# A change to a kernel

A Trainium2 kernel in raw Bass. Each change is traced through the code before it is run; then its result is given, and at the end why.

## The inputs

From the reference program:

~~~python
D_MODEL = 2048
BATCH = 1
SEQ = 256
DEPTH = 2
N_MIXERS = 3
EPS = 1e-6
Q_BLOCK = 128
MLSTM_HEADS = 8
MLSTM_DV = D_MODEL // MLSTM_HEADS
MLSTM_DQK = MLSTM_DV // 2
MLSTM_CHUNK = 128
MLSTM_CONV = 3
MLSTM_QK_CH = 2 * MLSTM_HEADS * MLSTM_DQK
MLSTM_COLS = MLSTM_QK_CH + 2 * MLSTM_HEADS * MLSTM_DV + 4 * MLSTM_HEADS
MLA_HEADS = D_MODEL // 128
MLA_NOPE = 128
MLA_ROPE = 64
MLA_DV = 128
MLA_KV_RANK = 512
ROPE_BASE = 10000.0
MLA_COLS = MLA_HEADS * (MLA_NOPE + MLA_ROPE) + MLA_KV_RANK + MLA_ROPE
DIL_GROUPS = ((128, 1), (512, 4), (2048, 16))
DIL_HEADS = D_MODEL // 256
DIL_DH = 128
DIL_COLS = len(DIL_GROUPS) * 3 * DIL_HEADS * DIL_DH
N_EXPERTS = 16
N_GROUPS = 4
EXPERTS_PER_GROUP = N_EXPERTS // N_GROUPS
TOP_K = 2
D_EXPERT = D_MODEL // 4
kernel_name = "hybrid_mlstm_mla_dilated_moe_encoder"
~~~

The reference program's inputs, by name, type and shape:

~~~text
x: float32 [1, 256, 2048]
norm_mix: float32 [2, 2048]
norm_ffn: float32 [2, 2048]
a_w_in: float32 [1, 2048, 6176]
a_conv_w: float32 [1, 3, 2048]
a_gate_b: float32 [1, 32]
a_out_norm: float32 [1, 2048]
a_w_out: float32 [1, 2048, 2048]
b_w_in: float32 [1, 2048, 3648]
b_kv_norm: float32 [1, 512]
b_w_ukv: float32 [1, 512, 4096]
b_q_norm: float32 [1, 192]
b_k_norm: float32 [1, 192]
b_w_out: float32 [1, 2048, 2048]
c_w_in: float32 [0, 2048, 9216]
c_q_norm: float32 [0, 3, 128]
c_k_norm: float32 [0, 3, 128]
c_w_out: float32 [0, 1024, 2048]
router_w: float32 [2048, 16]
router_b: float32 [16]
moe_w_gate: float32 [2, 16, 2048, 512]
moe_w_up: float32 [2, 16, 2048, 512]
moe_w_down: float32 [2, 16, 512, 2048]
~~~

## The kernel

This version passes the check below. Parts that the changes do not touch are left out, as marked.

~~~python
import concourse.bass as bass
from concourse import mybir
from contextlib import ExitStack
P = 128
D = 2048
SEQ = 256
NT = SEQ // P
DC = D // P
EPS = 1e-6
UNIT_K = 4
UNIT_C = 512
RING = 8
# ... lines 13 to 27 left out
N_EXP = 16
# ... lines 29 to 32 left out
PAIRS = N_EXP // 2
SLOTS = 64
EXTRA = SEQ // SLOTS - 1
OVER_PAIRS = EXTRA * (N_EXP // 2)
PAIR_UNITS = 24
LAYER_PAIRS = PAIRS + OVER_PAIRS
LAYER_GATHERS = LAYER_PAIRS + 1
MIDDLE = PAIRS - 2
C_ID = 0
C_TRI = 128
C_ONE = 256
C_IOTA = 384
C_MASK = 640
C_LT = 896
C_COS = 912
C_SIN = C_COS + 2 * ROPE
C_ALL = C_SIN + 2 * ROPE
MASKED = 1e30
TINY = 1.1754944e-38
V_MIX = 0
V_FFN = 32
V_CONV = 64
V_KV = 112
V_ROWS = 116
V_OUT = 116
V_ALL = 132
U_QK = 0
U_V = U_QK + 16
U_O = U_V + 16
# ... lines 62 to 67 stand in the diff
U_BOUT = U_PAIRS + 5 * (HEADS_B // 2)
# ... lines 69 to 89 stand in the diff
        slots.append(s)
        turns.append(held[s])
    return slots, turns
PLACE, TURN = places()
S_CKV = U_MOE0
S_PAIRS = S_CKV + 4
S_BOUT = S_PAIRS + 5 * (HEADS_B // 2)
S_ALL = S_BOUT + 16
ROW = 40
NORMS = ("n0", "n2")
TURNS = ("h", "n2")
N2_BANKS = (0, 4, 6, 2)
OVER_PE = (("gathered", 4 * OVER_PAIRS + 4), ("a_turned", OVER_PAIRS), ("sel_turned", OVER_PAIRS), ("y_done", 3 * OVER_PAIRS),
           ("scattered", 8 * OVER_PAIRS))
OVER_ACT = (("sig", OVER_PAIRS), ("at_ready", OVER_PAIRS), ("y_ready", 4 * OVER_PAIRS))
OVER_DVE = (("sel_ready", OVER_PAIRS + 1), ("xg_ready", 4 * OVER_PAIRS + 4), ("a_ready", 2 * OVER_PAIRS),
            ("sct_ready", OVER_PAIRS), ("x_added", 8 * OVER_PAIRS), ("y_low", 4 * OVER_PAIRS))
def pair_turn(l, i):
    return LAYER_PAIRS * l + i + (OVER_PAIRS if i >= MIDDLE else 0)
def gather_turn(l, i):
    return LAYER_GATHERS * l + i + (OVER_PAIRS + 1 if i >= MIDDLE else 0)
OUT_BANKS = (((6, 7), (0, 1), (2, 3), (0, 1)), ((6, 7), (4, 5), (1, 3), (0, 2)))
HEAD_ORDER = ((0, 0), (0, 1), (0, 2), (1, 0), (1, 1), (1, 2), (0, 3), (1, 3),
              (2, 0), (2, 1), (2, 2), (2, 3), (3, 0), (3, 1), (3, 2), (3, 3))
OUT_ORDER = ((0, 0), (0, 1), (0, 2), (1, 0), (1, 1), (1, 2), (2, 0), (2, 1),
             (0, 3), (1, 3), (2, 2), (2, 3), (3, 0), (3, 1), (3, 2), (3, 3))
N_PAIR = HEADS_B // 2
class Chain:
    def __init__(self, eng, sem, base=0):
        self.eng, self.sem, self.base, self.n = eng, sem, base, 0
    def __call__(self, ins):
        self.n += 1
        ins.then_inc(self.sem, 1)
        self.eng.wait_ge(self.sem, self.base + self.n)
def trunk(nc, w, out):
# ... lines 125 to 131 left out
    with ctx:
# ... lines 133 to 135 left out
        def sem(name):
            if name not in sems:
                sems[name] = ctx.enter_context(nc.semaphore(name))
            return sems[name]
# ... lines 140 to 142 left out
        def at(name, offset, shape, dt=f32):
            return nc.alloc_sbuf_tensor_at(name, shape, dt, offset=offset)
        def sb(name, shape, dt=f32):
# ... lines 146 to 150 left out
            return at(name, offset, shape, dt)
        X = sb("X", [P, NT, D])
# ... lines 153 to 156 left out
        HI = [sb(f"HI{s}", [P, UNIT_K, UNIT_C], f32r) for s in range(2)]
        OV = [at(f"OV{s}", over_at + s * UNIT_K * UNIT_C * 4, [P, UNIT_K, UNIT_C]) for s in range(4)]
        OVER_DOUBLE = [at(f"OVD{s}", over_at + 2 * s * UNIT_K * UNIT_C * 4, [P, 2, UNIT_K, UNIT_C]) for s in range(2)]
        WIDE_DOUBLE = at("WIDED", over_at - 2 * UNIT_K * UNIT_C * 4, [P, 2, UNIT_K, UNIT_C])
        DOUBLE = {}
        ring, LO = [], []
        for s in range(RING):
            here = top[0]
            if s % 2 == 0:
                DOUBLE[s] = at(f"DOUBLE{s}", here, [P, 2, UNIT_K, UNIT_C])
            ring.append(sb(f"ring{s}", [P, UNIT_K, UNIT_C]))
            LO.append(at(f"LO{s}", here, [P, UNIT_K, UNIT_C], f32r))
        DOUBLE[RING + 2], DOUBLE[RING + 4], DOUBLE[RING + 6] = OVER_DOUBLE[1], WIDE_DOUBLE, OVER_DOUBLE[0]
        CON = sb("CON", [P, C_ALL])
# ... lines 171 to 183 left out
        SSB = sb("SSB", [P, NT, D // UNIT_C])
        TRI_R, ONE_R = (sb(f"{n}_R", [P, P], f32r) for n in ("TRI", "ONE"))
        PS = ctx.enter_context(nc.psum_tensor("PS", [P, 8, 512], f32))
        IDENT = CON[:, C_ID:C_ID + P]
        TRI = CON[:, C_TRI:C_TRI + P]
        ONES = CON[:, C_ONE:C_ONE + P]
        AREA_W = 13760
        area_at = top[0]
        AREA = sb("AREA", [P, AREA_W])
        WGP = [at(f"WG_{n}", area_at + 4 * a, [P, DC, P], f32r) for n, a in (("hi", 4096), ("lo", 6144))]
        WKRP = [at(f"WKR_{n}", area_at + 4 * a, [P, DC, ROPE], f32r) for n, a in (("hi", 10680), ("lo", 11704))]
        CKH = at("CKH", area_at + 4 * 11704, [P, RC, SEQ], f32r)
        CKL = at("CKL", area_at + 4 * 12728, [P, RC, SEQ], f32r)
        def carve(whole, limit, sizes):
            at_, views = 0, {}
            for name, shape in sizes:
# ... lines 200 to 202 left out
                v = whole[:, at_:at_ + n]
# ... lines 204 to 212 left out
        a_ = carve(AREA, AREA_W, [
            ("QKT", (DC, SEQ)), ("VA", (NT, HEADS_A, VW)), ("R", (SEQ,)), ("COLT", (8, ROW)), ("MP", (8,)),
            ("RSEL", (2, 2 * SEQ)), ("KW", (2, P)), ("CS", (2, VW)), ("Z", (2, SEQ)),
            ("NS", (4, VW)), ("DEN", (8,)), ("DT", (2, SEQ)), ("OGS", (NT, UNIT_C))])
        a_["WG"] = a_["RSEL"][:, 0, :].rearrange("p (c n) -> p c n", c=DC)
        a_["T"] = a_["OGS"]
        HTH = at("HTH", area_at, [P, DC, SEQ], f32r)
        HTL = at("HTL", area_at + 4 * DC * SEQ, [P, NT, HEADS_A // 2, 2 * VW], f32r)
        RS = [at(f"RS_{n}", area_at + 4 * (8808 + SEQ * 2 * n), [P, 2 * SEQ], f32r) for n in range(2)]
        XT0 = at("XT0", over_at, [P, DC, SEQ])
        a_.update(carve(XNF, 2 * D, [
            ("PAD", (2, SEQ + 2)), ("CT", (2, SEQ)), ("SGC", (2, SEQ)), ("LI", (SEQ,)),
            ("LF", (SEQ,)), ("T1", (SEQ,)), ("T2", (SEQ,)), ("B", (SEQ,)), ("RQ", (4, SEQ))]))
        b_ = carve(AREA, 11704, [
            ("OT", (DC, SEQ)), ("KVP", (2 * NT, UNIT_C)), ("QP", (NT, PAIR_Q)), ("QG", (DQ_B,)), ("KG", (DQ_B,)),
            ("KR", (NT, ROPE)), ("KRT", (NT, ROPE)), ("KRR", (NT, ROPE)), ("SS", (8,)), ("RT", (8,)), ("RN", (8,)),
            ("HB", (3072,))])
        b_.update(carve(AREA, DC * SEQ, [("CKV", (NT, RANK)), ("FREE", (DC, ROPE)), ("T", (2, 512)), ("JUNK", (RANK,))]))
        b_["WKR"] = AREA[:, 9656:10680].rearrange("p (c n) -> p c n", c=DC)
        b_["T4"] = AREA[:, 4608:6656].rearrange("p (a b) -> p a b", a=4)
        KRX = AREA[0:ROPE, 7424:7680]
        XNT = XNF.rearrange("p (n a b) -> p n a b", n=8, a=4)
        DIAG = a_["R"].rearrange("p (t c) -> p t c", t=NT)
        SQUARE = a_["QKT"].rearrange("p a b -> p (a b)")[:, 0:D]
        def gate_types(v, y):
            return v.rearrange("p c (y d h) -> p c y d h", y=2, d=2)[:, :, y, :, 0:HEADS_A]
        HB = [XNF[:, 0:3072], b_["HB"]]
        SQ = XNF[:, 3072:4096]
        m_ = carve(AREA, 9104, [
            ("XT", (DC, SEQ)), ("SEL", (2, P)), ("SELG", (2, P)), ("XG", (DC, P)), ("SIG", (F,)), ("A", (F,)),
            ("AT", (FC, P)), ("GP", (NT, 2)), ("GS", (1,)),
            ("SC", (NT, N_EXP)), ("SR", (NT, N_EXP)), ("GATE", (NT, N_EXP)),
# ... lines 245 to 250 stand in the diff
        XTF = (XT0, m_["XT"])
        def head_slots(v, g, cols):
            return v[:, :, :].rearrange("p (y s) n -> p s y n", y=2)[:, 2 * g:2 * g + 2, :, cols]
        def pair_slots(v):
            return v.rearrange("p (s y n) -> p s y n", s=2, y=2)
        rows_ = carve(AREA, AREA_W, [("ROWS", (P,)), ("ROWS2", (P,))])
        ROWS, ROWS2 = rows_["ROWS"], rows_["ROWS2"][0:16, :]
        def hb(p, at, shape):
            n = 1
            for s in shape:
                n *= s
            v = HB[p][:, at:at + n]
            if len(shape) == 2:
                v = v.rearrange("p (a b) -> p a b", a=shape[0])
            if len(shape) == 3:
                v = v.rearrange("p (a b c) -> p a b c", a=shape[0], b=shape[1])
            return v
        QN = [hb(0, 256 * p, (NT, NOPE)) for p in range(2)]
        KN = [hb(0, 512 + 256 * p, (NT, NOPE)) for p in range(2)]
        RQ_, RK_, ROT, ROS = (hb(0, 1024 + 256 * n, (NT, 2, ROPE)) for n in range(4))
        QKN = [hb(0, 2048 + 512 * p, (512,)) for p in range(2)]
        QKR = hb(1, 0, (512,))
        PR = [hb(1, 512 + 512 * p, (2, SEQ)) for p in range(2)]
        PT = [hb(1, 1536 + 512 * p, (2, SEQ)) for p in range(2)]
        def pair_sums(a, g):
            return SMA[:, a, :].rearrange("p (t h) -> p t h", t=NT)[:, :, 2 * g:2 * g + 2]
        def vec(at, n=1):
            return VEC[:, ds(at, n)]
        def vec4(at):
            return VEC[:, at:at + 4].unsqueeze(2).broadcast_to([P, 4, P])
        def ps4(bank):
            return PS[:, bank, :].rearrange("p (a b) -> p a b", a=4)
        def unit_arrived(eng, u):
            eng.wait_ge(sem(f"unit_loaded_{PLACE[u]}"), 16 * TURN[u])
        def flat(v):
            return v[:, :, :].rearrange("p k c -> p (k c)")
        def flat4(v):
            return v[:, :, :, :].rearrange("p h k c -> p (h k c)")
        def in_double(u):
            return DOUBLE[PLACE[u] // 2 * 2][:, PLACE[u] % 2, :, :]
        def gate_rows(layer):
            return (w[n][layer].rearrange("e (q p k) f -> e q p (k f)", p=P, k=2 * UNIT_K)
                    for n in ("moe_w_gate", "moe_w_up"))
        def down_rows(layer):
            return w["moe_w_down"][layer].rearrange("e (c p k) d -> e c p (k d)", p=P, k=2)
        def half(v, k):
            return v[:, UNIT_K * UNIT_C * k:UNIT_K * UNIT_C * (k + 1)]
        def expert_sources(wg, wu, wd, i):
            for q in range(2):
                for m in (wg, wu):
                    for e in range(2):
                        yield m[2 * i + e, q]
            for c in range(2):
                for e in range(2):
                    yield wd[2 * i + e, c]
        def stream(s):
            return s if s < S_CKV else s - S_CKV + U_CKV
        def width(s):
            return PAIR_Q if S_PAIRS <= s < S_BOUT and (s - S_PAIRS) % 5 < 4 else UNIT_C
        block = ctx.enter_context(nc.Block())
        @block.sync
        def _(sp):
# ... lines 313 to 319 stand in the diff
                sp.dma_start(flat(slot) if len(src.shape) == 2 else slot[:, :, 0:src.shape[-1]], src)\
                    .then_inc(sem(f"unit_loaded_{PLACE[u]}"), 16)
            def matrix(base, view, blocks, first_col):
                def body(i):
                    for n in range(8):
                        c = first_col + UNIT_C * (2 * i + n // 4)
                        unit(base + n, view[n % 4][:, :, ds(c, UNIT_C)], i)
                if base == 0:
                    body(0)
                    small_loads()
                    base, first_col, blocks = base + 8, first_col + 2 * UNIT_C, blocks - 2
                if blocks == 2:
                    body(0)
                else:
                    with sp.Fori(0, blocks // 2) as i:
                        body(i)
            def k_view(m):
                return m.rearrange("(q k p) c -> q p k c", p=P, k=UNIT_K)
# ... lines 338 to 375 stand in the diff
                sp.dma_start(CON[:, C_TRI:C_ALL], w["consts"][:, C_TRI:C_ALL]).then_inc(sem("tables_loaded"), 16)
                sp.dma_start(RW[:, :, :], w["router_w"].rearrange("(c p) n -> p c n", p=P)).then_inc(sem("router_loaded"), 16)
                sp.dma_start(RB[:, :], w["router_b"].rearrange("(a n) -> a n", a=1).broadcast_to([P, N_EXP]))\
                    .then_inc(sem("router_loaded"), 16)
                sp.wait_ge(sem("wg_zeroed"), 3)
                for d in range(2):
                    for y in range(2):
                        sp.dma_start(GBC[32 * d:32 * d + HEADS_A, y:y + 1],
                                     w["a_gate_b"][0, (2 * d + y) * HEADS_A:(2 * d + y + 1) * HEADS_A]
                                     .rearrange("(h a) -> h a", a=1)).then_inc(sem("gate_bias"), 16)
            for t in range(NT):
                sp.dma_start(X[:, t, :], w["x"][0, t * P:(t + 1) * P, :]).then_inc(sem(f"x_loaded_{t}"), 16)
            a_in = k_view(w["a_w_in"][0])
            matrix(U_QK, a_in, 4, 0)
            matrix(U_V, a_in, 4, QK_CH)
            matrix(U_O, a_in, 4, QK_CH + D)
            a_out = k_view(w["a_w_out"][0])
            for n, (b, k) in enumerate(HEAD_ORDER):
                unit(U_AOUT + n, a_out[k][:, :, ds(UNIT_C * b, UNIT_C)])
            experts(0, U_MOE0)
# ... lines 396 to 402 stand in the diff
            for i in range(HEADS_B // 2):
                for n in range(4):
                    unit(U_PAIRS + 5 * i + n, b_in[n][:, :, i * PAIR_Q:(i + 1) * PAIR_Q])
                if i == 0:
                    sp.wait_ge(sem("x_final"), 8)
                    sp.dma_start(b_["QG"], w["b_q_norm"].broadcast_to([P, DQ_B])).then_inc(sem("qk_gains"), 16)
                    sp.dma_start(b_["KG"], w["b_k_norm"].broadcast_to([P, DQ_B])).then_inc(sem("qk_gains"), 16)
                unit(U_PAIRS + 5 * i + 4, ukv[:, :, i * UNIT_C:(i + 1) * UNIT_C])
            b_out = k_view(w["b_w_out"][0])
            for n, (b, k) in enumerate(OUT_ORDER):
                unit(U_BOUT + n, b_out[k][:, :, ds(UNIT_C * b, UNIT_C)])
            experts(1, U_MOE1)
            for d in range(4):
                sp.wait_ge(sem("x_final"), 8 + 2 * d + 2)
                cols = slice(UNIT_C * d, UNIT_C * (d + 1))
                sp.dma_start(out.rearrange("b (t p) d -> p (b t) d", p=P)[:, :, cols], X[:, :, cols]).then_inc(sem("stored"), 16)
            sp.wait_ge(sem("stored"), 16 * 4)
        @block.gpsimd
        def _(pool):
            pool.dma_start(VFF[:, :, :].rearrange("p l (q k) -> p l q k", k=2 * UNIT_K),
                           w["norm_ffn"].rearrange("l (q p k) -> p l q k", p=P, k=2 * UNIT_K)).then_inc(sem("gains_loaded"), 16)
            for part in WGP:
                pool.memset(part[:, :, :].bitcast(f32), 0.0).then_inc(sem("wg_zeroed"), 1)
            pool.memset(GBC[:, :], 0.0).then_inc(sem("wg_zeroed"), 1)
            for g in range(4):
                pool.wait_ge(sem("x0_hi"), g + 1)
# ... lines 429 to 435 left out
            for l in range(2):
# ... lines 437 to 449 left out
                wg, wu = gate_rows(l)
                wd = down_rows(l)
                with pool.If(flag > 0):
                    with pool.Fori(0, EXTRA) as q:
                        with pool.Fori(0, PAIRS) as i:
                            j = q * PAIRS + i
                            whole = list(expert_sources(wg, wu, wd, i))
                            srcs = [half(whole[2 * b + e], k) for b in range(PAIR_UNITS // 4) for k in range(2) for e in range(2)]
                            for n, src in enumerate(srcs):
                                pool.wait_ge(sem(f"over_free_{l}"), j * PAIR_UNITS + n + 1)
                                pool.sem_inc(sem("over_turns"), 1)
                                pool.dma_start(flat(OV[n % 4]), src).then_inc(sem(f"over_loaded_{l}_{n % 4}"), 16)
                    pool.wait_ge(sem(f"over_free_{l}"), 4 + OVER_PAIRS * PAIR_UNITS)
                pool.sem_inc(sem("over_done"), 1)
        @block.tensor
        def _(pe):
            used = sem("unit_used")
            def turn_tokens(v, g, t, bank):
                for k in range(4):
                    c = 4 * g + k
                    last = pe.transpose(PS[:, bank, k * P:(k + 1) * P], v[:, t, c * P:(c + 1) * P], IDENT)
                last.then_inc(sem("turned"), 1)
            def three(out, l, r, first, last):
                pe.matmul(out, l[0], r[0], start=first, stop=False)
                pe.matmul(out, l[0], r[1], start=False, stop=False)
                return pe.matmul(out, l[1], r[0], start=False, stop=last)
            def token_unit(s, banks, lhs, k0, first, last, by_block=False, tokens=None, weights_first=False):
                n = width(s)
                high, low = HI[s % 2], LO[PLACE[stream(s)]]
# ... lines 479 to 484 left out
                for blocks in ([0], [1]) if by_block else ([0, 1],):
                    for p, (part, weights, what) in enumerate(passes):
# ... lines 487 to 490 left out
                        for kk in range(UNIT_K):
                            for t in blocks:
                                mm = pe.matmul(PS[:, banks[t], 0:n], lhs(k0 + kk, t)[part], weights[:, kk, 0:n],
                                               start=first and kk == 0 and p == 0, stop=last and kk == UNIT_K - 1 and p == 2)
                    if by_block and blocks == [0]:
                        mm.then_inc(sem("first_block"), 1)
                mm.then_inc(used, 1)
# ... lines 498 to 504 left out
            def router_side(l, free, before):
                def turn(b):
                    for t in range(NT):
                        pe.wait_ge(sem(free), before + 2 * b + t + 1)
                        for k in range(4):
                            c = 4 * b + k
                            last = pe.transpose(PS[:, 4 + t, k * P:(k + 1) * P], X[:, t, c * P:(c + 1) * P], IDENT)
                        last.then_inc(sem("x_turned"), 1)
                def logits(b):
# ... lines 514 to 519 left out
                return turn, logits
# ... lines 521 to 526 left out
            for n in range(8):
# ... lines 528 to 532 left out
                for k in range(4):
                    c = 4 * g + k
                    last = pe.transpose(PS[:, n, k * P:(k + 1) * P], X[:, t, c * P:(c + 1) * P], IDENT)
                last.then_inc(sem("x0_turned"), 1)
            def spread_roots():
                pe.wait_ge(sem("tables_loaded"), 16)
                pe.wait_ge(sem("diag_ready"), 1)
                for t in range(NT):
                    last = pe.matmul(PS[:, 7, t * P:(t + 1) * P], ONES, DIAG[:, t, :], start=True, stop=True)
                last.then_inc(sem("roots_spread"), 1)
            for b in range(4):
                for n in range(4):
# ... lines 545 to 550 left out
                    for p, (weights, tokens) in enumerate(((HI[u % 2], XTH), (HI[u % 2], XTL), (LO[PLACE[u]], XTH))):
# ... lines 552 to 556 left out
                        for ch in range(4):
                            if b >= 2 and n == 0 and p == 0:
                                pe.wait_ge(sem("qk_free"), 4 * (b - 2) + ch + 1)
                            for kk in range(UNIT_K):
                                k = UNIT_K * n + kk
                                last = pe.matmul(PS[:, 4 * (b % 2) + ch, 0:SEQ], weights[:, kk, ch * P:(ch + 1) * P],
                                                 tokens[:, k, :], start=k == 0 and p == 0, stop=k == DC - 1 and p == 2)
                    last.then_inc(used, 1)
                    if b == 0 and n == 2:
                        spread_roots()
            def v_block(b):
# ... lines 568 to 571 left out
                for n in range(4):
                    token_unit(U_V + 4 * b + n, (2 * (b % 2), 2 * (b % 2) + 1), XTP, UNIT_K * n, n == 0, n == 3)
# ... lines 574 to 590 left out
            for h in range(HEADS_A):
                def o_unit(n):
# ... lines 593 to 596 left out
                    token_unit(u, (6, 7), XTP, UNIT_K * q, q == 0, q == 3)
# ... lines 598 to 607 left out
                else:
                    pe.wait_ge(sem("v_free"), 2 * (D // UNIT_C))
# ... lines 610 to 640 left out
            def head_unit(k):
                b, n = HEAD_ORDER[k]
                token_unit(U_AOUT + k, OUT_BANKS[0][b], HTP, UNIT_K * n, n == 0, n == 3, k == 15, chunks("h", n))
            turn, logits = router_side(0, "aout_free", 0)
            pe.wait_ge(sem("router_loaded"), 32)
            pe.wait_ge(sem("o_free"), 2 + HEADS_A)
            for k in range(3):
                head_unit(k)
            pe.wait_ge(sem("intra_ready"), 4 * HEADS_A)
            pe.wait_ge(sem("inter_read"), HEADS_A)
            for t in range(NT):
                pe.wait_ge(sem("xn_ready"), 7 + t)
                turn_tokens(XN, 3, t, 2 + t)
            for k in range(3, 8):
                head_unit(k)
            turn(0)
            pe.wait_ge(sem("xt_tmp"), 8)
            head_unit(8)
            logits(0)
            turn(1)
            head_unit(9)
            logits(1)
            head_unit(10)
            head_unit(11)
            pe.wait_ge(sem("aout_free"), 4)
            head_unit(12)
            turn(2)
            head_unit(13)
            logits(2)
            head_unit(14)
# ... lines 671 to 677 stand in the diff
                pe.matmul(PS[:, 1, N_EXP:2 * N_EXP], TRI_R[:, :], MK[:, 1, :], start=False, stop=True)\
                    .then_inc(sem("positions"), 1)
                pe.matmul(PS[:, 5, 0:N_EXP], ONE_R[:, :], MK[:, 0, :], start=True, stop=False)
                pe.matmul(PS[:, 5, 0:N_EXP], ONE_R[:, :], MK[:, 1, :], start=False, stop=True)\
                    .then_inc(sem("counts"), 1)
            def turn_final(g):
                for t in range(NT):
                    pe.wait_ge(sem("x_final"), 2 * g + t + 1)
                    turn_tokens(X, g, t, N2_BANKS[g] + t)
            def experts(l, base):
                def order(n):
                    return n // 4 * 4 + 2 * (n % 2) + n // 2 % 2
                def gather(m, j, groups=range(4), first=False):
                    pe.wait_ge(sem(m + "sel_ready"), j + 1)
                    for g in groups:
                        bank = 2 + g % 2
                        if first:
                            pe.wait_ge(sem("xn_ffn"), 8 * l + NT * (g + 1))
                        if g >= 2:
                            pe.wait_ge(sem(m + "xg_ready"), 4 * j + g - 1)
                        for k in range(4):
                            c = 4 * g + k
                            for t in range(NT):
                                last = pe.matmul(PS[:, bank, k * P:(k + 1) * P], XN[:, t, c * P:(c + 1) * P],
                                                 m_["SEL"][:, t, :], start=(t == 0), stop=(t == NT - 1))
                        last.then_inc(sem(m + "gathered"), 1)
                def scatter(m, j, d, final=False):
                    pe.wait_ge(sem(m + "y_low"), 4 * j + d + 1)
                    for t in range(NT):
                        if d > 0 and final:
                            pe.wait_ge(sem("x_final"), 8 * l + 2 * d + t - 1)
                        elif d > 0:
                            pe.wait_ge(sem(m + "x_added"), 8 * (j - l) + 2 * d + t - 1)
                        pe.matmul(PS[:, 2 + t, :], SCT[:, t * P:(t + 1) * P], YH[:, d, :], start=True, stop=False)
                        pe.matmul(PS[:, 2 + t, :], SCT[:, t * P:(t + 1) * P], YL[:, d, :], start=False, stop=True)\
# ... lines 713 to 722 stand in the diff
                        if first:
                            gather(m, g, (2 * q, 2 * q + 1), True)
                        for up in range(2):
                            for k in range(2):
                                if first and up == 0:
                                    pe.wait_ge(sem(m + "xg_ready"), 4 * g + 2 * q + k + 1)
                                units = [8 * q + 4 * up + 2 * e + k for e in range(2)]
                                for n in units:
                                    arrived(n)
                                for kk in range(UNIT_K):
                                    c = 8 * q + UNIT_K * k + kk
                                    for e in range(2):
                                        last = pe.matmul(PS[64 * e:64 * e + 64, up, :], m_["XG"][:, c, 64 * e:64 * e + 64],
                                                         slot(units[e])[:, kk, :], start=(c == 0), stop=(c == DC - 1))
                                        if kk == UNIT_K - 1:
                                            finished(last, units[e])
                                if k == 0 and prev and (following or 2 * q + up < 3):
                                    scatter(m, j - 1, 2 * q + up)
                    if following:
                        if prev:
                            pe.wait_ge(sem(m + "x_added"), 8 * (j - l))
                        gather(m, following)
                    elif prev:
                        scatter(m, j - 1, 3)
                    pe.wait_ge(sem(m + "a_ready"), 2 * j + 2)
                    for c in range(FC):
# ... lines 749 to 757 left out
                    for c in range(FC):
                        units = [16 + 4 * (c // 2) + 2 * e + c % 2 for e in range(2)]
                        for n in units:
                            arrived(n)
                        for d in range(4):
                            if c == 0 and d == 2:
                                pe.wait_ge(sem(m + "sct_ready"), j + 1)
                            for e in range(2):
                                last = pe.matmul(PS[64 * e:64 * e + 64, 4 + d, :], m_["AT"][:, c, 64 * e:64 * e + 64],
                                                 slot(units[e])[:, d, :], start=(c == 0), stop=(c == FC - 1))
                                if d == 3:
                                    finished(last, units[e])
                            if c == FC - 1 and d < 3:
                                last.then_inc(sem(m + "y_done"), 1)
                    if following:
                        pe.wait_ge(sem(m + "xg_ready"), 4 * following + 4)
                m = "m_"
                def overflow():
                    with pe.Fori(0, EXTRA) as q:
                        with pe.Fori(0, PAIRS) as i:
                            k = q * PAIRS + i
                            j, g = k + MIDDLE + LAYER_PAIRS * l, k + MIDDLE + 1 + LAYER_GATHERS * l
                            for d in range(4):
                                scatter(m, j - 1, d)
                            pe.wait_ge(sem(m + "x_added"), 8 * (j - l))
                            gather(m, g)
                            pair(m, j, g, 0, lambda n: pe.wait_ge(sem(f"over_loaded_{l}_{order(n) % 4}"),
                                                                  16 * (PAIR_UNITS // 4) * k + 16 * (order(n) // 4 + 1)),
                                 lambda n: OV[order(n) % 4], sem(f"over_free_{l}"), False, False)
                    gather(m, gather_turn(l, MIDDLE))
# ... lines 788 to 794 stand in the diff
                            overflow()
                        with pe.Else():
                            pe.drain()
                            for name, total in OVER_PE:
                                pe.sem_inc(sem(m + name), total)
                    if i == MIDDLE - 1:
                        flag = pe.value_load(FLAG[0:1, l:l + 1], min_val=0, max_val=1)
                    last_one = i == PAIRS - 1
                    ahead = 0 if last_one else LAYER_GATHERS * l + i + 1 if i < MIDDLE else gather_turn(l, i + 1)
                    pair(m, pair_turn(l, i), gather_turn(l, i), ahead, arrived, lambda n: in_double(u0 + n), used, True,
                         i > 0, i == 0)
                for d in range(4):
                    scatter(m, pair_turn(l, PAIRS - 1), d, True)
                    if l == 0 and d in (1, 2):
                        turn_final(d - 1)
            route(0)
            experts(0, U_MOE0)
            for n in range(4):
                token_unit(S_CKV + n, (0, 1), XTP, UNIT_K * n, n == 0, n == 3, False, chunks("n2", n), True)
                if n < 2:
                    turn_final(n + 2)
            pe.wait_ge(sem("few_lo"), 2)
            for k in range(DC):
                last = three(PS[0:ROPE, 4, 0:SEQ], [v[:, k, :] for v in WKRP], (XTH[:, k, :], XTL[:, k, :]),
                             k == 0, k == DC - 1)
            last.then_inc(sem("krope_done"), 1)
            def q_unit(i, n):
                if n == 0 and i:
                    pe.wait_ge(sem("q_read"), 2 * i)
                token_unit(S_PAIRS + 5 * i + n, (6, 7), XTP, UNIT_K * n, n == 0, n == 3)
# ... lines 825 to 828 left out
            def out_unit(k):
                b, n = OUT_ORDER[k]
                token_unit(S_BOUT + k, OUT_BANKS[1][b], XTP, UNIT_K * n, n == 0, n == 3, k == 15, ("ot_hi", "ot_ready", n + 1))
# ... lines 832 to 904 left out
            turn, logits = router_side(1, "bout_free", 0)
# ... lines 906 to 924 left out
            for b in range(3):
                turn(b)
                out_unit(12 + b)
                logits(b)
            out_unit(15)
            turn(3)
            logits(3).then_inc(sem("logits"), 1)
            route(1)
            experts(1, U_MOE1)
        @block.scalar
        def _(act):
# ... lines 936 to 942 left out
            def high(s):
# ... lines 944 to 946 left out
                    act.wait_ge(sem("unit_used"), stream(s - 2) + 1)
                act.activation(HI[s % 2][:, :, 0:n], ring[PLACE[u]][:, :, 0:n], ACT.Copy).then_inc(sem("hi_ready"), 1)
# ... lines 949 to 958 left out
            for t in range(NT):
# ... lines 960 to 962 left out
                act.activation(SQUARE, X[:, t, :], ACT.Square, accum_out=SSQ[:, t:t + 1]).then_inc(sem("squares"), 1)
# ... lines 964 to 984 left out
                act.wait_ge(sem("unit_used"), U_V + 4 * b + 4)
# ... lines 986 to 1042 left out
                    act.wait_ge(sem("unit_used"), u + 2)
# ... lines 1044 to 1054 left out
            high(U_AOUT + 1)
            high(U_AOUT + 2)
            head_roots(3)
            high(U_AOUT + 3)
            high(U_AOUT + 4)
            high_heads(3)
            def squares(l, free, before, b):
                for t in range(NT):
                    act.wait_ge(sem(free), before + 2 * b + t + 1)
                    xs = (slice(None), t, slice(UNIT_C * b, UNIT_C * (b + 1)))
                    act.activation(XN[xs], X[xs], ACT.Square, accum_out=SSB[:, t, b:b + 1])\
# ... lines 1066 to 1072 left out
            for n in range(5, 16):
                high(U_AOUT + n)
# ... lines 1075 to 1085 left out
            def experts(l, base):
                act.wait_ge(sem("logits"), l + 1)
# ... lines 1088 to 1091 left out
                for g in range(4):
                    q, k = g // 2, UNIT_K * (g % 2)
                    for t in range(NT):
                        act.activation(XN[:, t, UNIT_C * g:UNIT_C * (g + 1)].rearrange("p (k j) -> p k j", k=UNIT_K),
                                       X[:, t, :].rearrange("p (q j k) -> p q k j", q=2, k=2 * UNIT_K)[:, q, k:k + UNIT_K, :],
# ... lines 1097 to 1111 left out
                def main(i, j):
                    pair("m_", j, lambda n: act.wait_ge(sem("unit_used"), base + PAIR_UNITS * i + n))
# ... lines 1114 to 1116 left out
                with act.If(flag > 0):
                    with act.Fori(0, EXTRA) as q:
                        with act.Fori(0, PAIRS) as i:
                            k = q * PAIRS + i
                            pair("m_", k + MIDDLE + LAYER_PAIRS * l,
                                 lambda n: act.wait_ge(sem(f"over_free_{l}"), 4 + PAIR_UNITS * k + n))
# ... lines 1123 to 1126 left out
                for i in range(MIDDLE, PAIRS):
                    main(i, pair_turn(l, i))
            experts(0, U_MOE0)
# ... lines 1130 to 1145 left out
            act.wait_ge(sem("unit_used"), U_CKV + 4)
# ... lines 1147 to 1164 left out
                act.wait_ge(sem("unit_used"), U_PAIRS + 5 * i + 4)
# ... lines 1166 to 1171 left out
                act.wait_ge(sem("unit_used"), U_PAIRS + 5 * i + 5)
# ... lines 1173 to 1249 left out
            experts(1, U_MOE1)
        @block.vector
        def _(dve):
# ... lines 1253 to 1258 left out
            def low(s):
                u, n = stream(s), width(s)
                dve.wait_ge(sem("hi_ready"), s + 1)
                tt(LO[PLACE[u]][:, :, 0:n], ring[PLACE[u]][:, :, 0:n], HI[s % 2][:, :, 0:n], ALU.subtract)\
# ... lines 1263 to 1301 left out
                dve.wait_ge(sem("unit_used"), U_QK + 4 * (c // 4) + 4)
# ... lines 1303 to 1347 left out
            def one(v, d, at):
                rows = slice(0, 32) if d == 0 else slice(32, ROW)
                return v[rows, at:at + 1]
# ... lines 1351 to 1361 left out
            for d, at in ((0, P - 1), (1, P)):
                tt(one(MP, d, 0), one(B, d, at), one(R, d, at), ALU.add)
                last = ts(one(MP, d, 1), one(R, d, at), -1.0, None, ALU.mult)
# ... lines 1365 to 1402 left out
            dve.tensor_copy(ONES_R[0:ROW, :], ONES[0:ROW, :])
            dve.tensor_copy(TRI_R[:, :], TRI)
            dve.tensor_copy(ONE_R[:, :], ONES)
            stage(0)
            low(U_O)
            for h in range(HEADS_A):
# ... lines 1409 to 1439 left out
                if h == HEADS_A - 1:
                    low(U_AOUT + 1)
# ... lines 1442 to 1462 left out
            low(U_AOUT + 2)
            scale_heads(3)
            low(U_AOUT + 3)
            heads_turned(3, (2, 3))
            def add(l, free, until, b):
                for t in range(NT):
# ... lines 1469 to 1471 left out
                        dve.wait_ge(sem("unit_used"), until)
                    xs = X[:, t, UNIT_C * b:UNIT_C * (b + 1)]
                    tt(xs, PS[:, OUT_BANKS[l][b][t], :], xs, ALU.add).then_inc(sem(free), 1)
            def columns(l, gain, b):
# ... lines 1476 to 1479 left out
            def rooted(n, out):
                dve.wait_ge(sem("square_parts"), 8 * (n + 1))
                link(red(SSQ[:, 0:2], SSB[:, :, :], AX.X, ALU.add))
# ... lines 1483 to 1485 left out
            def route(l):
# ... lines 1487 to 1499 left out
                link(red(G3, G2.rearrange("p (a i) -> p a i", i=4), AX.X, ALU.add))
                link(stt(G5, G3, 1.5, SR.rearrange("p t e -> p (t e)"), ALU.is_lt, ALU.mult))
                link(red(G6[:, 0:8], G5.rearrange("p (a i) -> p a i", i=4), AX.X, ALU.add))
# ... lines 1503 to 1508 left out
                link(red(G6[:, 8:16], G2[:, 0:32].rearrange("p (a i) -> p a i", i=4), AX.X, ALU.add))
# ... lines 1510 to 1514 left out
                link(red(G5[:, 0:2], GATE, AX.X, ALU.add))
# ... lines 1516 to 1520 left out
            def counted(l):
                G5 = m_["G5"]
                dve.wait_ge(sem("counts"), l + 1)
                link(red(G5[:, 4:5], PS[:, 5, 0:N_EXP], AX.X, ALU.max))
                ts(FLAG[:, l:l + 1], G5[:, 4:5], float(SLOTS), None, ALU.is_gt).then_inc(sem("routed"), 1)
                dve.wait_ge(sem("routed"), l + 1)
            def experts(l):
                SEL, SELG, KEY, GATE = m_["SEL"], m_["SELG"], m_["KEY"], m_["GATE"]
                def chosen(out, i, first):
                    shape = [P, NT, 2, SLOTS]
                    slots = CON[:, ds(C_IOTA + first, SLOTS)].unsqueeze(1).unsqueeze(1).broadcast_to(shape)
                    return tt(out.rearrange("p t (e s) -> p t e s", e=2), slots,
                              KEY[:, :, ds(2 * i, 2)].unsqueeze(3).broadcast_to(shape), ALU.is_equal)
                def select(m, i, first):
                    chosen(SEL, i, first).then_inc(sem(m + "sel_ready"), 1)
                def select_again(m, j, i, first):
                    chosen(SELG, i, first)
                    dve.tensor_copy(m_["GP"], GATE[:, :, ds(2 * i, 2)])
                def add_block(m, j, d, counted):
                    for t in range(NT):
                        dve.wait_ge(sem(m + "scattered"), 8 * j + 2 * d + t + 1)
                        xs = X[:, t, d * UNIT_C:(d + 1) * UNIT_C]
# ... lines 1543 to 1552 left out
                def pair(m, j, following, ahead, products, prev, i, first):
                    select_again(m, j, i, first)
                    if following:
                        select(m, i + 1, first)
# ... lines 1557 to 1567 left out
                    elif prev:
# ... lines 1569 to 1578 left out
                base = (U_MOE0, U_MOE1)[l]
# ... lines 1580 to 1583 left out
                def main(i, j, following, ahead, prev):
                    pair(m, j, following, lambda: ahead, lambda n: dve.wait_ge(sem("unit_used"), base + PAIR_UNITS * i + n), prev, i, 0)
# ... lines 1586 to 1589 left out
                with dve.If(flag > 0):
                    dve.drain().then_inc(sem(f"over_free_{l}"), 4)
                    with dve.Fori(0, EXTRA) as q:
                        with dve.Fori(0, PAIRS) as i:
                            k = q * PAIRS + i
# ... lines 1595 to 1599 left out
                            pair(m, j, False, None, lambda n: dve.wait_ge(sem(f"over_free_{l}"), 4 + PAIR_UNITS * k + n), False, i, start)
# ... lines 1601 to 1606 left out
                for i in range(MIDDLE, PAIRS):
                    main(i, pair_turn(l, i), i < PAIRS - 1, gather_turn(l, i + 1), True)
                for d in range(4):
                    add_block(m, pair_turn(l, PAIRS - 1), d, "x_final")
# ... lines 1611 to 1617 left out
            for n in range(4, 8):
                low(U_AOUT + n)
            add(0, "aout_free", U_AOUT + 7, 0)
            low(U_AOUT + 8)
            add(0, "aout_free", U_AOUT + 8, 1)
            columns(0, V_FFN, 0)
            low(U_AOUT + 9)
            columns(0, V_FFN, 1)
            for n in range(10, 14):
                low(U_AOUT + n)
            add(0, "aout_free", U_AOUT + 12, 2)
            low(U_AOUT + 14)
            columns(0, V_FFN, 2)
            low(U_AOUT + 15)
            add(0, "aout_free", U_AOUT + 16, 3)
            columns(0, V_FFN, 3)
# ... lines 1634 to 1653 left out
            for t in range(NT):
                link(tt(b_["JUNK"][:, 0:RANK], CKV[:, t, :], CKV[:, t, :], ALU.mult))
                link(red(SSQ[:, t:t + 1], b_["JUNK"][:, 0:RANK], AX.X, ALU.add))
# ... lines 1657 to 1675 left out
            link(red(MPB[:, 0:2], KRR, AX.X, ALU.add))
# ... lines 1677 to 1681 left out
            def q_sums(i):
# ... lines 1683 to 1685 left out
                link(red(SS[:, 0:4], SQ[:, 0:NT * PAIR_Q].rearrange("p (a c) -> p a c", a=4), AX.X, ALU.add))
            def k_sums(i):
# ... lines 1688 to 1692 left out
                link(red(SS[:, 4:8], SQ[:, 0:4 * NOPE].rearrange("p (a c) -> p a c", a=4), AX.X, ALU.add))
# ... lines 1694 to 1724 left out
            def maxima(i):
                for p in range(2):
                    dve.wait_ge(sem("scores_b"), 2 * i + p + 1)
                    red(SM[:, p, 0:2], PS[:, 2 * p:2 * p + 2, 0:SEQ], AX.X, ALU.max,
# ... lines 1729 to 1770 left out
            columns(1, V_FFN + 16, 0)
            add(1, "bout_free", U_BOUT + 12, 2)
            low(S_BOUT + 13)
            columns(1, V_FFN + 16, 1)
            low(S_BOUT + 14)
            columns(1, V_FFN + 16, 2)
            low(S_BOUT + 15)
            add(1, "bout_free", U_BOUT + 16, 3)
            columns(1, V_FFN + 16, 3)
# ... lines 1780 to 1815 left out
~~~

## The check

Each version is built for the chip and then run in the instruction-level simulator with its race detector on. The run must end, and the outputs must be finite and agree with the reference within bounds. A version can fail by a data race, a semaphore race, a deadlock, NaN or inf, wrong values, a read of memory that it has not written, or a refusal by the build. The simulator fills memory that was never written with NaN and refuses most reads of bytes that still belong to an earlier tile. The race detector takes semaphore waits and drains, with what follows from them, as order. Queue order serves between TensorE's matmuls and transposes, except in the row-tile case below; on another engine it does not order a compute instruction's write after an earlier compute instruction's read, whatever the distance. It also counts as data races, when nothing orders them, two engines on one PSUM bank and 32-partition quadrant, reads included; two matmuls from different row tiles of one tiling mode into one bank and quadrant; and two Pool instructions in which different Q7 cores both read or both write the same 16 partitions, the cores being counted from each operand's start partition. A wait on an engine's compute instruction covers its earlier compute instructions. Most reads of SBUF or PSUM bytes last written under another tensor's name are refused, padding included.

## Change 1, to the kernel above

~~~diff
--- before.py
+++ after.py
@@ -62,6 +62,8 @@
 U_AOUT = U_O + 16
 U_MOE0 = U_AOUT + 16
 WIDE = 2 * RING
+ONCE = 2
+EARLY = WIDE + ONCE
 HALVES = 4
 U_CKV = U_MOE0 + PAIRS * PAIR_UNITS
 U_PAIRS = U_CKV + 4
@@ -69,21 +71,30 @@
 U_MOE1 = U_BOUT + 16
 PAIR_Q = 2 * DQ_B
 U_ALL = U_MOE1 + PAIRS * PAIR_UNITS
+FINE = 56
+SINGLES = ({6, 7, 10, 11, *range(EARLY, FINE)}, {6, 7, 10, 11, 12, 13, 16, 17, *range(EARLY, FINE)})
+def in_turn(k):
+    return k // 4 * 4 + (0, 2, 1, 3)[k % 4]
+def before_in_slot(k):
+    return k - EARLY if k < 2 * WIDE else k - WIDE
+def expert(u):
+    return U_MOE0 <= u < U_CKV or u >= U_MOE1
+def split(u):
+    k, singles = (u - U_MOE0, SINGLES[0]) if u < U_CKV else (u - U_MOE1, SINGLES[1])
+    return expert(u) and (k in singles or k >= PAIRS * PAIR_UNITS - HALVES)
 def places():
-    slots, turns, held = [], [], [0] * WIDE
-    def expert(u):
-        return U_MOE0 <= u < U_CKV or u >= U_MOE1
-    def split(u):
-        return any(end - HALVES <= u < end for end in (U_CKV, U_ALL))
+    slots, turns, held = [], [], [0] * EARLY
+    def seat(k):
+        return k if k < WIDE - ONCE else k + ONCE if k < WIDE else (k - ONCE) % WIDE
     for u in range(U_ALL):
         if u < U_MOE0:
             s = u % RING
         elif u < U_CKV:
-            s = (u - U_MOE0) % WIDE
+            s = seat(u - U_MOE0)
         elif u < U_MOE1:
             s = (u - U_CKV) % RING
         else:
-            k = (u - U_MOE1) % WIDE
+            k = seat(u - U_MOE1)
             s = (k + U_MOE1 - U_CKV) % RING if k < RING else k
         if not expert(u) or s % 2 == 0 or split(u):
             held[s] += 1
@@ -245,6 +256,7 @@
             ("KEY", (NT, N_EXP)), ("G1", (NT * 4 * N_EXP,)), ("G2", (NT * 4 * N_EXP,)),
             ("G3", (NT * N_EXP,)), ("G4", (NT * N_EXP,)), ("G5", (NT * N_EXP,)), ("G6", (NT * N_EXP,))])
         DOUBLE[RING] = at(f"DOUBLE{RING}", area_at + 4 * 9664, [P, 2, UNIT_K, UNIT_C])
+        DOUBLE[WIDE] = at(f"DOUBLE{WIDE}", area_at, [P, 2, UNIT_K, UNIT_C])
         YH, YL = (at(f"Y_{n}", area_at + 4 * a, [P, 4, UNIT_C], f32r) for n, a in (("hi", 0), ("lo", 2048)))
         SCT = at("SCT", area_at + 4 * 9392, [P, SEQ], f32r)
         MK = at("MK", area_at + 4 * 9104, [P, NT, N_EXP], f32r)
@@ -313,7 +325,7 @@
             used = sem("unit_used")
             def unit(u, src, i=0):
                 if U_CKV <= u < U_CKV + RING:
-                    sp.wait_ge(used, u - WIDE + 1)
+                    sp.wait_ge(used, U_MOE0 + in_turn(before_in_slot(u - U_MOE0)) + 1)
                 elif u >= RING:
                     sp.wait_ge(used, u - RING + 1 + 8 * i)
                 slot = ring[PLACE[u]]
@@ -338,38 +350,63 @@
             def experts(layer, base):
                 wg, wu = gate_rows(layer)
                 wd = down_rows(layer)
-                def room(u):
-                    if u - base >= WIDE:
-                        sp.wait_ge(used, u - WIDE + 2)
-                    elif u - base < RING:
-                        sp.wait_ge(used, u - RING + 2)
-                    elif u - base > RING:
-                        sp.wait_ge(used, base)
-                        if layer == 0 and u - base == RING + 6:
-                            sp.wait_ge(sem("logits"), 1)
+                def room(k, units):
+                    last = max(in_turn(before_in_slot(k + n)) for n in range(units))
+                    sp.wait_ge(used, base + last + 1)
                 def double(u, src):
-                    room(u)
                     sp.dma_start(flat4(DOUBLE[PLACE[u]]), src).then_inc(sem(f"unit_loaded_{PLACE[u]}"), 16)
+                def single(u, src):
+                    sp.dma_start(in_double(u).rearrange("p k c -> p (k c)"), half(src, u % 2))\
+                        .then_inc(sem(f"unit_loaded_{PLACE[u]}"), 16)
+                first = list(expert_sources(wg, wu, wd, 0))
+                def early(k):
+                    double(base + k, first[k // 2])
+                def early_half(k):
+                    single(base + k, first[k // 2])
                 if layer == 0:
+                    sp.wait_ge(used, U_AOUT)
+                    early(12)
                     sp.wait_ge(sem("xt_ready"), 8)
+                    early(8)
                 else:
                     sp.wait_ge(sem("ot_ready"), 4)
-                double(base + RING, list(expert_sources(wg, wu, wd, 0))[RING // 2])
+                    early(8)
+                for k in (0, 2, 4):
+                    sp.wait_ge(used, base + k - RING + 2)
+                    early(k)
+                if layer:
+                    early_half(12)
+                    early_half(16)
+                sp.wait_ge(used, base - 1)
+                early_half(6)
+                early_half(10)
+                sp.wait_ge(used, base)
+                early_half(7)
+                early_half(11)
+                if layer == 0:
+                    early(14)
+                    sp.wait_ge(sem("logits"), 1)
+                    early(16)
+                else:
+                    early_half(13)
+                    early_half(17)
+                    sp.wait_ge(sem("logits"), 2)
+                    early(14)
+                all_of = [src for i in range(PAIRS) for src in expert_sources(wg, wu, wd, i)]
+                for k in sorted(range(EARLY, FINE), key=lambda k: in_turn(before_in_slot(k))):
+                    room(k, 1)
+                    single(base + k, all_of[k // 2])
                 for i in range(PAIRS):
                     if i == MIDDLE:
                         sp.wait_ge(sem("over_done"), layer + 1)
-                    srcs = list(expert_sources(wg, wu, wd, i))
-                    whole = srcs if i < PAIRS - 1 else srcs[:-HALVES // 2]
-                    for n, src in enumerate(whole):
-                        if i or 2 * n != RING:
-                            double(base + PAIR_UNITS * i + 2 * n, src)
-                u = base + PAIRS * PAIR_UNITS - HALVES
-                for k in range(2):
-                    for e in range(2):
-                        if k == 0:
-                            room(u + 2 * e)
-                        sp.dma_start(DOUBLE[PLACE[u + 2 * e]][:, k, :, :].rearrange("p k c -> p (k c)"), half(srcs[-2 + e], k))\
-                            .then_inc(sem(f"unit_loaded_{PLACE[u + 2 * e + k]}"), 16)
+                    for n in range(PAIR_UNITS // 2):
+                        k = PAIR_UNITS * i + 2 * n
+                        if FINE <= k < PAIRS * PAIR_UNITS - HALVES:
+                            room(k, 2)
+                            double(base + k, all_of[k // 2])
+                for k in sorted(range(PAIRS * PAIR_UNITS - HALVES, PAIRS * PAIR_UNITS), key=in_turn):
+                    room(k, 1)
+                    single(base + k, all_of[k // 2])
             def small_loads():
                 sp.dma_start(a_["WG"], w["a_w_in"][0].rearrange("(c p) n -> p c n", p=P)[:, :, QK_CH + 2 * D:])\
                     .then_inc(sem("wg_loaded"), 16)
@@ -396,7 +433,7 @@
             b_in = k_view(w["b_w_in"][0])
             for n in range(4):
                 unit(U_CKV + n, b_in[n][:, :, Q_COLS:Q_COLS + RANK])
-            sp.wait_ge(used, U_CKV - WIDE + RING + 2)
+            sp.wait_ge(used, U_CKV - WIDE + RING + ONCE + 2)
             sp.dma_start(b_["WKR"], w["b_w_in"][0].rearrange("(c p) n -> p c n", p=P)[:, :, Q_COLS + RANK:])\
                 .then_inc(sem("wkr_loaded"), 16)
             ukv = w["b_w_ukv"][0].rearrange("(k p) c -> p k c", p=P)
@@ -671,7 +708,11 @@
             head_unit(15)
             turn(3)
             logits(3).then_inc(sem("logits"), 1)
+            def keep_on(bank, *columns):
+                for n in columns:
+                    pe.matmul(PS[:, bank, 0:n], ONES, X[:, 0, 0:n], start=True, stop=True)
             def route(l):
+                keep_on(0, 512, 512, 512, 512)
                 pe.wait_ge(sem("mask_ready"), l + 1)
                 pe.matmul(PS[:, 1, 0:N_EXP], TRI_R[:, :], MK[:, 0, :], start=True, stop=True)
                 pe.matmul(PS[:, 1, N_EXP:2 * N_EXP], ONE_R[:, :], MK[:, 0, :], start=True, stop=False)
@@ -713,10 +754,7 @@
                             .then_inc(sem(m + "scattered"), 1)
                 def pair(m, j, g, following, arrived, slot, consumed, whole, prev, first=False):
                     def finished(mm, n):
-                        if not whole:
-                            mm.then_inc(consumed, 1)
-                        elif n % 2:
-                            mm.then_inc(consumed, 2)
+                        mm.then_inc(consumed, 1)
                     if not first:
                         pe.wait_ge(sem(m + "xg_ready"), 4 * g + 4)
                     for q in range(2):
@@ -788,7 +826,7 @@
                 for i in range(PAIRS):
                     u0 = base + PAIR_UNITS * i
                     def arrived(n):
-                        if n % 2 == 0 or (i == PAIRS - 1 and n >= PAIR_UNITS - HALVES):
+                        if n % 2 == 0 or split(u0 + n):
                             unit_arrived(pe, u0 + n)
                     if i == MIDDLE:
                         with pe.If(flag > 0):
~~~

### Trace

1. Hunks in order.
   - Constants: ONCE=2, EARLY=18, FINE=56, SINGLES, `in_turn`, `before_in_slot`, `split`, and `seat` in `places()`. These alter PLACE and TURN of expert units and add slots 16 and 17.
   - New view DOUBLE[16] over AREA floats 0..4095.
   - `unit`: a new wait for U_CKV..U_CKV+7.
   - SP `experts`: early loads, half loads, new waits.
   - The WKR wait grows by ONCE.
   - PE `keep_on` writes bank 0 in `route`.
   - `finished` increments `unit_used` once per unit.
   - `arrived` also waits on split odd units.

2. Numbers: U_AOUT=48, U_MOE0=64, U_CKV=256, U_PAIRS=260, U_BOUT=300, U_MOE1=316, U_ALL=508. Per layer k=0..191. `seat`: k=0..13 stay; 14,15 go to 16,17; 16,17 go to 14,15; 18 goes to 0; 31 to 13; 32 to 14; 34 to 0. `before_in_slot`: 18→0, 31→13, 32→16, 34→18. Inside the layer these match the seats.

3. Consumption order. A pair finishes units [8q+4up+2e+k] with k outer: 0,2,1,3, then 4,6,5,7. The down units go 16,18,17,19,20,22,21,23. `in_turn` gives positions (0,2,1,3), so unit 1 is third and unit 2 second: equal. With one increment per finished unit, "used ≥ base + in_turn(x) + 1" means exactly that x is finished.

4. `keep_on(0, ...)` overwrites bank 0 while a DVE add might still read it? `OUT_BANKS[0][3]` is (0,1) and `OUT_BANKS[1][3]` is (0,2). `turn(3)` waits for `before + 2*3 + t + 1`, which is 8 at t=1, so all eight adds are done. The router sums cannot be in bank 0, since they stay open while output block 3 accumulates there. ONES and X are both fp32, 512 columns fill one bank, and X is next changed only after later `scattered` increments. No conflict arises here.

5. Early loads, layer 0. Ring slots 0 and 1 were held by units 56 and 57; the wait is 64-8+2=58. Unit 6 goes to slot 6, held by unit 62, wait 63; unit 7 waits 64. DOUBLE[16] covers HTH (4096 floats at `area_at`), read until head unit 15; `early(14)` stands behind used ≥ 64. YH and YL overwrite those bytes only after `y_done` of pair 0, and that follows units 14 and 15 on PE. Slot 14 is XT0, loaded behind `logits` ≥ 1. The lines that fix what lies just below and above `over_at` are left out, so slots 10 and 12 are not settled from their layout.

6. Layer 1 early loads. Units k<8 sit in (k+60)%8, so k=0 is in slot 4, held by unit 308; the wait 316-8+2=310 covers 308 and 309. Unit 14 writes AREA 0.. where `m_["XT"]` lies, behind `logits` ≥ 2, the last router read. Closed by that wait.

7. Steady loads. k=18 (single) waits for in_turn(0)+1=1; k=34 waits for in_turn(18)+1=18, as 18 finishes at position 17. k=56 (double) waits for max(in_turn(40), in_turn(41))+1 = 43. The last singles, 188..191, wait for in_turn(172..175)+1, at most 176, so used ≥ 240. Among expert units TURN counts odd slots only for split units, and `arrived` waits on the same predicate.

8. Handover from layer 0 to U_CKV. `places()` keeps `s = (u - U_CKV) % RING` for this range, so U_CKV+n goes to slot n for n=0..7. Who held slot n last? `seat(k) = (k-2)%16`, so slot 0 was last held by k=178, slot 1 by 179, slot 2 by 180, slot 3 by 181, slot 7 by 185. k=176 sits in seat 174%16 = 14.

9. Does the wait cover that? It is `sp.wait_ge(used, U_MOE0 + in_turn(before_in_slot(u - U_MOE0)) + 1)`. For u=256, u-U_MOE0 is 192, `before_in_slot(192)` is 176, in_turn(176)=176, so used ≥ 241. Slot 0 needs in_turn(178)=177, so used ≥ 242. For u=257: in_turn(177)=178, used ≥ 243; slot 1 needs in_turn(179)+1=180, so 244. For u=258: in_turn(178)+1=178, so 242, already covered by 243; slot 2 needs in_turn(180)+1=181, so 245. For u=259: in_turn(179)+1=180, so 244; slot 3 needs in_turn(181)+1=183, so 247. Every one falls short: the formula asks for the former occupant of the rotated seat, while these units use unrotated ring slots.

10. Could an earlier SP wait supply the rest? Step 7 puts the last one at 240, and `over_done` belongs to pair 6. After `experts(0, U_MOE0)` come only `b_in = ...` and the four `unit` calls; the larger wait, `U_CKV - WIDE + RING + ONCE + 2` = 252, comes after them. That wait is right for slot 8, whose last pair is 186,187 (64+188=252), which confirms the two-unit shift missing in `unit`.

11. Consequence. k=178 is n=10 of pair 7. The increment to 241 comes from n=8's last matmul at kk=3; n=10's last matmul, which reads `in_double` slot 0, is issued after it. The SP DMA of unit 256 writes `ring[0]`, the same bytes. So nothing orders read and write. Slot 1 has the same gap against n=11. At slot 2, PE may not even have waited for k=180's own load, so two DMAs could also feed `unit_loaded_2` unordered; that comes after slots 0 and 1.

12. Weighing. The DMA of U_CKV into slot 0 against the PE read of unit k=178 is unordered on every schedule, and the race detector judges order by waits and not by timing. The semaphore overlap on `unit_loaded_2` and possible wrong CKV or expert values come later. No deadlock shows, as these waits are too small, not too large. The forecast is a data race on the ring slots at the end of layer 0's experts.

Verdict before the run: it fails with a data race (chance of passing: 5 in 100).

### Result

The version failed with a data race.

~~~text
RaceCondition: Single-core race (core 0)
WRITE(ring0_63) without proper synchronization with prior op READ(DOUBLE0_62) which is PE instruction #3357, but this WRITE is only synchronized with PE instructions through #3356. The current op is SDMA packets on HWDGE queue of SP (qSPDynamicHW) engines 0,1,2,3,4,5,6,7,8,9,10,11,12,13,14,15 (#193 on engine 0).
Prior Instruction I-5630 :  PE Matmult out=[dt.float32@PS_set+262144:[[4096, 64], [1, 512]]] in=[dt.float32@DOUBLE0_62_set+1536:[[4096, 128], [1, 512]], dt.float32@AREA_99_set+6080:[[13760, 128], [1, 64]]] start_tensor_calc=False stop_tensor_calc=False tile_size=(128, 64) tile_position=(0, 64)  update:S[unit_used]++1
Current Instruction I-586 :  SP DMACopy wait:S[unit_used]>=241 out=[dt.float32@ring0_63_set:[[2048, 128], [512, 4], [1, 512]]] in=[dt.float32@in_b_w_in_set+3072:[[3648, 128], [466944, 4], [1, 512]]] queue=qSPDynamicHW mode=Copy oob_is_err=True cce_op=AluOpType.bypass single_packet=False ant_dge_precooked=True  update:S[unit_loaded_0]+=16
~~~

## Trying a fix

Step 9 found this: I-586 is the DMA of U_CKV into slot 0, waiting for `unit_used` >= 241, while the PE matmul reading `DOUBLE0` is on unit k=178, which needs 242. The formula omits the rotation by `ONCE`; adding it names 178 to 185 for all eight slots.

~~~diff
--- before.py
+++ after.py
@@ -326,5 +326,5 @@
             def unit(u, src, i=0):
                 if U_CKV <= u < U_CKV + RING:
-                    sp.wait_ge(used, U_MOE0 + in_turn(before_in_slot(u - U_MOE0)) + 1)
+                    sp.wait_ge(used, U_MOE0 + in_turn(before_in_slot(u - U_MOE0 + ONCE)) + 1)
                 elif u >= RING:
                     sp.wait_ge(used, u - RING + 1 + 8 * i)
~~~

The waits for U_CKV to U_CKV+7 become 242, 244, 245, 247, 246, 248, 249 and 251, each the count at which the last matmul on that slot's former unit has finished. None exceeds 256, so the layer's own increments satisfy them and no deadlock arises. The remaining risk is a later fault in left-out ACT or DVE lines that rewrite the high, low or token areas, whose last units have moved too. Chance of passing: 87 in 100.

The patched version passed the check.

The pass confirms that waits of 242, 244, 245 and 247 protect slots 0 to 3; the patched version was not run on a chip. U_CKV+4 to U_CKV+7 come behind the wait for 252 that stands before the load of `WKR`, so their new waits, at most 251, add nothing. The patch cures the fault, asks for exact counts and gives up no part of the change. The risk named for left-out ACT and DVE lines was a guess; no fault showed.

## Why change 1 failed

A wait for a count covers PE instructions only through the one that gave that count, as the message and the check have it. Before the change the seats were not rotated, and `finished` raised `unit_used` by two at each odd unit. The old `u - WIDE + 1` was therefore met only after the slot's former unit had finished.

On a chip the order is missing too. The Trainium skill's architecture page calls unsynchronised access by independent engines a real hazard. At 241 only one matmul is missing, and the DMA's first-byte latency may hide it. Slot 2 stays two counts short, since the wait for 243 already stands before it, and slot 3 stays three short. What a chip would compute was not run.

The trace in hindsight. The forecast before the run was right, and steps 8 and 9 decided it. The message confirms step 11's pair, a DMA write and the PE read just after the awaited matmul. The gaps at slots 1 to 3 follow from the code but were not run to a report. The second fault named, two loads feeding `unit_loaded_2`, is absent from the patched version: 245 means k=180 was consumed, hence loaded. Step 5 left slots 10 and 12 open because of left-out lines; the pass of the patched version shows no simulator objection there. Step 4 inferred where router sums lie without seeing those lines.

To carry over. When a change alters which unit holds which slot, or how the counter of finished units rises, recompute by hand who last held each slot and at which count that holder finishes. Do so also for the first units of the next range, even where their own slots have not changed.
